# A change to a kernel

A Trainium2 kernel in raw Bass for eight cores. Each change is traced through the code before it is run; then its result is given, and at the end why.

## The inputs

From the reference program:

~~~python
D_MODEL = 1024
BATCH = 8
SEQ = 4096
DEPTH = 2
DEC_BATCH = 8
DEC_SEQ = 32
PAST_LEN = 4096
CHUNK = 64
N_EVEN = (DEPTH + 1) // 2
N_ODD = DEPTH // 2
POOL_GROUPS = 4
POOL_WINDOWS = (2, 4, 8, 16)
POOL_WIDTH = D_MODEL // 2
POOL_GROUP_DIM = POOL_WIDTH // POOL_GROUPS
POOL_HIST = max(POOL_WINDOWS) - 1
ATT_WIDTH = D_MODEL // 2
ATT_HEADS = 8
ATT_HEAD_DIM = ATT_WIDTH // ATT_HEADS
LEFT_CHUNKS = 8
BAND = LEFT_CHUNKS * CHUNK
REL_CLIP = 128
ML_WIDTH = D_MODEL
ML_HEADS = 4
ML_HEAD_DIM = ML_WIDTH // ML_HEADS
EVEN_IN = 2 * POOL_WIDTH + 4 * ATT_WIDTH
ODD_IN = 5 * ML_WIDTH + 2 * ML_HEADS
RMS_EPS = 1e-6
LN_EPS = 1e-6
def setup_inputs(seed: int = 0) -> dict:
    key = jax.random.key(seed)
    ks = jax.random.split(key, 20)
    nrm = jax.random.normal
    f32 = jnp.float32
    cache_rows = min(BAND, PAST_LEN)
    b_i = 0.1 * nrm(ks[16], (N_ODD, ML_HEADS), f32)
    b_f = jnp.linspace(3.0, 6.0, ML_HEADS, dtype=f32)[None, :] + 0.1 * nrm(ks[17], (N_ODD, ML_HEADS), f32)
    return {
        "x_prompt": nrm(ks[0], (BATCH, SEQ, D_MODEL), f32),
        "x_sample": nrm(ks[1], (DEC_BATCH, DEC_SEQ, D_MODEL), f32),
        "cache_pool": nrm(ks[2], (N_EVEN, DEC_BATCH, POOL_HIST, POOL_WIDTH), f32),
        "cache_k": nrm(ks[3], (N_EVEN, DEC_BATCH, cache_rows, ATT_HEADS, ATT_HEAD_DIM), f32),
        "cache_v": nrm(ks[4], (N_EVEN, DEC_BATCH, cache_rows, ATT_HEADS, ATT_HEAD_DIM), f32),
        "state_C": 0.05 * nrm(ks[5], (N_ODD, DEC_BATCH, ML_HEADS, ML_HEAD_DIM, ML_HEAD_DIM), f32),
        "state_n": 0.5 * jnp.abs(nrm(ks[6], (N_ODD, DEC_BATCH, ML_HEADS, ML_HEAD_DIM), f32)),
        "state_m": nrm(ks[7], (N_ODD, DEC_BATCH, ML_HEADS), f32),
        "norm_pre": 1.0 + 0.05 * nrm(ks[8], (DEPTH, D_MODEL), f32),
        "norm_post": 1.0 + 0.05 * nrm(ks[9], (DEPTH, D_MODEL), f32),
        "w_in_even": nrm(ks[10], (N_EVEN, D_MODEL, EVEN_IN), f32) * D_MODEL ** -0.5,
        "w_pool_mix": nrm(ks[11], (N_EVEN, POOL_GROUPS, POOL_GROUP_DIM, POOL_GROUP_DIM), f32) * POOL_GROUP_DIM ** -0.5,
        "pool_scale": 1.0 + 0.1 * nrm(ks[12], (N_EVEN, POOL_WIDTH), f32),
        "rel_bias": 0.5 * nrm(ks[13], (N_EVEN, ATT_HEADS, 2 * REL_CLIP + 1), f32),
        "w_out_even": nrm(ks[14], (N_EVEN, POOL_WIDTH + ATT_WIDTH, D_MODEL), f32) * (POOL_WIDTH + ATT_WIDTH) ** -0.5,
        "w_in_odd": nrm(ks[15], (N_ODD, D_MODEL, ODD_IN), f32) * D_MODEL ** -0.5,
        "b_gate_odd": jnp.concatenate([b_i, b_f], axis=-1),
        "mlstm_norm": 1.0 + 0.05 * nrm(ks[18], (N_ODD, ML_WIDTH), f32),
        "w_out_odd": nrm(ks[19], (N_ODD, ML_WIDTH, D_MODEL), f32) * ML_WIDTH ** -0.5,
    }
~~~

## The kernel

This version passes the check below. Parts that the changes do not touch are left out, as marked.

~~~python
import numpy as np
from contextlib import ExitStack
import concourse.bass as bass
import concourse.mybir as mybir
from concourse.bass_utils import run_bass_kernel_spmd
F32 = mybir.dt.float32
BF16 = mybir.dt.bfloat16
ALU = mybir.AluOpType
AF = mybir.ActivationFunctionType
AX = mybir.AxisListType
D = 1024
T = 4096
NS = 32
NMT = 8
# ... lines 15 to 30 left out
    def tick(self, *key):
        self.n += self.by
        self.marks[self.flat(key)] = self.n
        return self.sem, self.by
    def at(self, *key):
        if "second" not in self.marks:
            return self.sem, 1
        return self.sem, self.marks[self.flat(key)]
# ... lines 39 to 42 left out
    def now(self):
        return self.sem, self.n
class Seq:
# ... lines 46 to 48 left out
    def wait_ge(self, sem, value):
        if self.met.get(sem.name, 0) < value:
            self.met[sem.name] = value
            self.e.wait_ge(sem, value)
class Banks:
# ... lines 54 to 58 left out
        self.before = {}
# ... lines 60 to 62 left out
        self.before[key] = [self.held[a] for a in areas if a in self.held]
# ... lines 64 to 71 left out
    def free(self, key, sigs):
        out = []
        for k in self.before[key]:
            for name, event in self.marks.get(("emptied", self.layer, k), {}).items():
                out.append(sigs[name].at(*event))
        return out
SIGNALS = (
    "pe_hT", "pe_bank", "pe_S", "pe_pv", "pe_attT", "pe_out", "pe_kT", "pe_ro", "pe_upd", "pe_outT",
    "a_sq", "a_h", "a_bank", "a_tanh", "a_exp", "a_e4", "a_post", "a_kT", "a_m", "a_C", "a_hc", "a_ctr",
    "v_const", "v_e4", "v_hT", "v_V", "v_gate", "v_pool", "v_mix", "v_PT", "v_nrm", "v_atk", "v_att", "v_y", "v_res",
# ... lines 82 to 84 left out
LOADS = (
    "d_ident", "d_gpre", "d_const", "d_x0", "d_x1", "d_xq0", "d_xq1", "d_xq2", "d_xq3", "d_y0", "d_y1", "d_y2", "d_y3", "d_o0", "d_o1", "d_bias", "d_mask", "d_small", "d_wmix",
    "d_wV", "d_wk", "d_wu", "d_wq", "d_wgp", "d_wga", "d_wout", "d_ck", "d_cv", "d_x1s",
# ... lines 88 to 94 stand in the diff
TABLED = ((0, 2, 1), None, (2, 4, 0), (1, 4, 0), (0, 3, 0))
def parts(m, j):
    return [p for p in GROUPS[j] if m or p[0] >= 0]
def groups_of(m):
    return [(hp, j) for hp in range(4) for j in range(5) if parts(m, j)]
def l0_order(banks):
# ... lines 101 to 104 left out
    def after(n, *s):
        later.append([n, s])
# ... lines 107 to 114 left out
    def dense(item):
        kind = item[0]
        if kind == "call":
            order.extend(s for s in item[1:] if s[0] != "ld" or s[1] < 4 * NMT)
            return
        banks.ring(item)
        order.append(item)
        passed()
        if kind in ("gp", "ga"):
            after(1, "gate", *item)
        elif kind == "out":
            after(1, "y", *item[1:])
            if item[2] == 1:
                after(1, "rms", item[1])
                after(2 if item[1] >= 4 * NMT - 4 else 3, "res", item[1])
        elif kind == "mix":
            after(1, "mixed", item[1], item[2])
    def cost(item):
        return {"hT": 0.45, "mix": 0.25, "call": 0.0, "pool_p": 0.2, "s_hT": 0.3, "kTc": 0.3, "s_cpool": 0.2, "s_mix": 0.2, "s_feat": 0.9}.get(item[0], 1.73)
    def in_proj(m):
        items = []
        for j in range(4):
            items.append(("V", m, j))
            if m == NMT - 1:
                items.append(("kt", m, j))
        for kind, cs in (("k", range(4)), ("q", range(4)), ("u", range(4)), ("ga", (0, 1)), ("gp", range(4)), ("ga", (2, 3))):
            for c in cs:
                items.append((kind, m, c))
        if m + 1 < NMT:
            g = 4 * (m + 1)
            for at, what in ((("k", m, 0), (("sq", g),)), (("k", m, 2), (("sq", g + 1),)), (("q", m, 2), (("h", g), ("ld", g + 2))),
                             (("u", m, 2), (("h", g + 1), ("ld", g + 3))), (("gp", m, 1), (("sq", g + 2),)), (("gp", m, 3), (("sq", g + 3),))):
                items.insert(items.index(at) + 1, ("call",) + what)
            if m >= 0:
                items.insert(items.index(("ga", m, 2)) + 1, ("hT", g))
                items.insert(items.index(("hT", g)) + 1, ("call", ("h", g + 2), ("ld", g + 4)))
                items.insert(items.index(("ga", m, 3)) + 1, ("hT", g + 1))
                items.insert(items.index(("hT", g + 1)) + 1, ("call", ("h", g + 3), ("ld", g + 5)))
        return items
    def spread_pool(m, items):
        at = min(2, len(items))
        items.insert(at, ("call", ("pool", m)))
        for g in range(4):
            at = min(at + (2 if g < 3 else 5), len(items))
            items.insert(at, ("call", ("pooled", m, g)) + ((("hist", m),) if g == 3 and m < NMT - 1 else ()))
# ... lines 160 to 169 stand in the diff
        items.insert(items.index(("call", ("pooled", NMT - 1, 3))) + 1, ("call", ("s_ld",)))
        return items
    def round_items(r):
        items = []
        new = in_proj(r + 1) if r + 1 < NMT else []
        g0 = 4 * (r + 1)
        if new:
            n = 4 if r + 1 == NMT - 1 else 2
            early, new = new[:n], new[n:]
            if r < 0:
                items.extend([("hT", g0), ("call", ("h", g0 + 2), ("ld", g0 + 4)), ("hT", g0 + 1), ("call", ("h", g0 + 3), ("ld", g0 + 5))])
                items.extend(early)
                items.extend([("hT", g0 + 2), ("hT", g0 + 3)])
            else:
                at = early.index(("V", r + 1, 1))
                items.extend([early[0], ("hT", g0 + 2)] + early[1:at + 1] + [("hT", g0 + 3)] + early[at + 1:])
# ... lines 186 to 188 left out
        items += new
        if 0 <= r < NMT:
# ... lines 191 to 198 stand in the diff
            first = items.index(("V", r + 1, 3)) + 1 if r + 1 < NMT else 6 if r < NMT else 0
            last = items.index(("mix", r, 0)) if r < NMT else 0
            for j in range(3, -1, -1):
# ... lines 202 to 207 left out
                items[first + (last - first) * j // 4:first + (last - first) * j // 4] = [("call",) + loads, ("out", g, 0), ("out", g, 1)]
# ... lines 209 to 217 left out
    for r in range(-1, NMT):
        items = round_items(r)
# ... lines 220 to 223 left out
        def take():
            item = items.pop(0)
            while item[0] == "out" and pending and pending[0][0] < r:
# ... lines 227 to 260 left out
    items = round_items(NMT)
    for hp in range(4):
        for item in items[3 * hp:3 * hp + 3]:
# ... lines 264 to 300 left out
def l1_order(banks):
# ... lines 302 to 309 left out
    def after(n, s):
        later.append([n, s])
    def put(s):
        kind = s[0]
# ... lines 314 to 316 left out
        if kind in ("hT", "kT", "outT", "ctr", "cin"):
            banks.ring(s)
        elif kind in DENSE and s not in banks.area:
            lead(s)
        elif kind in ("S", "gT"):
# ... lines 322 to 327 left out
        if kind in DENSE:
# ... lines 329 to 360 left out
        items = [("k", c, 0), ("k", c, 1), ("o", c, 0)]
# ... lines 362 to 414 left out
        items = dense(c, pp)
        at = steps(c, p, pp, items)
# ... lines 417 to 482 left out
def build_nc(marks):
    nc = bass.Bass("TRN2", target_bir_lowering=False)
    def din(name, shape):
        return nc.dram_tensor(name, shape, F32, kind="ExternalInput").ap()
    def dout(name, shape):
        return nc.dram_tensor(name, shape, F32, kind="ExternalOutput").ap()
# ... lines 489 to 498 left out
    w0in = din("w0in", [128, 8, 3072])
# ... lines 500 to 507 left out
    w1in = din("w1in", [128, 8, 5128])
# ... lines 509 to 528 left out
    with ExitStack() as st:
        S = {n: Sig(nc, st, n, marks) for n in SIGNALS}
        S.update({n: Sig(nc, st, n, marks, 16) for n in LOADS})
        WA = st.enter_context(nc.sbuf_tensor("WA", [128, 24576], BF16))
        WB = st.enter_context(nc.sbuf_tensor("WB", [128, 24672], BF16))
        xr = st.enter_context(nc.sbuf_tensor("xr", [128, 2, D], F32))
# ... lines 535 to 537 left out
        Wg = st.enter_context(nc.sbuf_tensor("Wg", [128, 8, 36], BF16))
        gml_t = st.enter_context(nc.sbuf_tensor("gml_t", [128, 8], F32))
        bgc = st.enter_context(nc.sbuf_tensor("bgc", [36, 1], F32))
        xq = st.enter_context(nc.sbuf_tensor("xq", [128, 2, D], F32))
        hT_qT = st.enter_context(nc.sbuf_tensor("hT_qT", [128, 8, 512], BF16))
        W1 = {kind: WA[:, n * 8192:(n + 1) * 8192].rearrange("p (k f) -> p k f", k=8) for n, kind in enumerate(EARLY_W1)}
        W1.update({kind: WB[:, n * 8192:(n + 1) * 8192].rearrange("p (k f) -> p k f", k=8) for n, kind in enumerate(LATE_W1)})
        def fence(q, layer):
            for s in S.values():
                if layer == 0 and s.name in ["d_x1s", "d_y0", "d_y1", "d_y2", "d_y3"] + ["d_w1" + kind for kind in EARLY_W1 + LATE_W1]:
                    continue
                q.wait_ge(s.sem, marks.get(("fence", layer, s.name), 0))
# ... lines 550 to 552 left out
                s.layer = layer + 1
        with ExitStack() as st0:
            def sb0(name, shape, dt=F32):
# ... lines 556 to 562 stand in the diff
            kR = WB[:, 8192:14336].rearrange("p (c b t) -> p c b t", c=4, b=12)
            Vr = WB[:, 14336:20576].rearrange("p (b h d) -> p b h d", b=12, h=8)
            gaK = WB[:, 20576:24672].rearrange("p (m c t) -> p m c t", m=2, c=4)
            h = sb0("h", [128, 2, D], BF16)
            hT = hT_qT
# ... lines 568 to 574 left out
            tg = sb0("tg", [128, 2, 512])
# ... lines 576 to 578 left out
            ysb = sb0("ysb", [128, D])
            junk = sb0("junk", [128, D], BF16)
            gpost_t = sb0("gpost_t", [128, D])
# ... lines 582 to 589 left out
            pms = sb0("pms", [128, 2, 2])
            prs = sb0("prs", [128, 2, 2])
            ostg = sb0("ostg", [128, 2, 512])
# ... lines 593 to 604 stand in the diff
            Vs = h[0:NS, 1, 0:512]
            uTf = uT[:].rearrange("p g t -> p (g t)")
            biasS_sb = uTf[:, 0:1280]
# ... lines 608 to 620 left out
            def bank(key):
                return pD[:, B.area[key][0], :]
# ... lines 623 to 628 left out
            def rows(g):
                if g == 2:
                    return ostg[:].rearrange("p a f -> p (a f)")
                if g == 3:
                    return tA[:].rearrange("p a f -> p (a f)")[:, 0:D]
# ... lines 634 to 636 left out
            def w_of(kind):
                return S["d_w" + {"kt": "k", "ut": "u"}.get(kind, kind)].at(0)
            def pe0(e):
# ... lines 640 to 643 left out
                def transposes(key, src, n, nt, done):
                    need_free(key)
                    out = bank(key).bitcast(BF16).rearrange("p (k t) -> p k t", k=8)
                    for kc in range(n):
# ... lines 648 to 663 stand in the diff
                    need_free(key)
                    for kc in range(8):
                        i = e.matmul(out=bank(key)[0:nt, :], lhsT=chunk(kc), rhs=W0out[:, kc, hf * 512:(hf + 1) * 512], start=kc == 0, stop=kc == 7)
                    i.then_inc(*S["pe_out"].tick(key))
                q.wait_ge(*S["v_const"].at("identb"))
                for s in order:
                    kind = s[0]
                    if kind == "hT":
                        q.wait_ge(*S["a_h"].at(s[1]))
                        transposes(s, h[:, s[1] % 2, :], 8, 128, "pe_hT")
                    elif kind in ("u", "q", "k", "gp"):
                        m, c = s[1:]
                        q.wait_ge(*w_of(kind))
                        q.wait_ge(*S["v_hT"].at(4 * m + 3))
                        need_free(s)
                        feat(s, bank(s), kind, c, hT).then_inc(*S["pe_bank"].tick(s))
                    elif kind in ("V", "kt", "ga"):
                        m, j = s[1:]
                        q.wait_ge(*S["v_hT"].at(4 * m + j))
                        tok(s, kind, hT[:, :, j * 128:(j + 1) * 128], 128)
                    elif kind == "mix":
# ... lines 685 to 688 left out
                        e.matmul(out=bank(s), lhsT=wmixb[:, g, :], rhs=pooledT[:, g, :], start=True, stop=True).then_inc(*S["pe_bank"].tick(s))
                    elif kind == "pool_p":
# ... lines 691 to 694 left out
                        i.then_inc(*S["pe_bank"].tick(s))
# ... lines 696 to 707 left out
                    elif kind == "pv":
# ... lines 709 to 711 left out
                        q.wait_ge(*S["v_V"].at("V", m, 3))
# ... lines 713 to 742 left out
                    elif kind == "s_cpool":
# ... lines 744 to 747 left out
                        i.then_inc(*S["pe_bank"].tick(s))
                    elif kind == "s_feat":
                        q.wait_ge(*S["v_hT"].at("s"))
# ... lines 751 to 753 left out
                        i.then_inc(*S["pe_bank"].tick(s))
                    elif kind == "s_tok":
                        tok(s, s[1], hTs, NS)
                    elif kind == "s_mix":
# ... lines 758 to 761 left out
                        i.then_inc(*S["pe_bank"].tick(s))
                    elif kind == "s_qk":
                        hp = s[1]
                        q.wait_ge(*S["a_bank"].at("kTc", 3))
                        q.wait_ge(*S["a_bank"].at("s_feat", "q"))
                        q.wait_ge(*S["a_bank"].at("s_feat", "k"))
# ... lines 768 to 798 left out
            def act0(e):
                q = Seq(e)
                def from_bank(key, out, src):
                    q.wait_ge(*S["pe_bank"].at(key))
# ... lines 803 to 814 left out
                for s in order:
# ... lines 816 to 828 left out
                    elif kind == "h":
                        g = s[1]
                        q.wait_ge(*S["g_rs"].at(g))
                        if g >= 2:
                            q.wait_ge(*S["pe_hT"].at("hT", g - 2))
                        e.activation(out=h[:, g % 2, :], in_=rows(g), func=AF.Copy, scale=rs[:, g:g + 1]).then_inc(*S["a_h"].tick(g))
                    elif kind == "u":
                        m, c = s[1:]
                        q.wait_ge(*(S["g_u"].at(m - 1) if m else S["g_set"].at("uT")))
                        from_bank(s, uT[:, c, 16:528], bank(s))
                    elif kind == "q":
# ... lines 840 to 842 left out
                        from_bank(s, qT[:, m % 2, c, :], bank(s))
                    elif kind == "k":
# ... lines 845 to 848 left out
                        from_bank(s, kR[:, c, b0:b0 + 4, :].rearrange("p b t -> p (b t)"), bank(s))
                    elif kind in ("gp", "ga"):
                        q.wait_ge(*S["pe_bank"].at(s))
                        slot = tanh_slot(s)
                        if tanh_before(s, 2) is not None:
                            q.wait_ge(*S["v_gate"].at(tanh_before(s, 2)))
                        e.activation(out=tg[:, slot, :], in_=bank(s), func=AF.Tanh, scale=0.5).then_inc(*S["a_tanh"].tick(s))
                    elif kind == "V" and s[1] == NMT - 1:
                        q.wait_ge(*S["v_V"].at(s))
                        if s[2]:
                            q.wait_ge(*S["d_o0"].at("v", s[2] - 1))
                        from_bank(s, ostg[:, 0, :], bank(s))
                    elif kind == "kt":
                        if s[2]:
# ... lines 863 to 869 stand in the diff
                        b = ex_slot[s[1:]]
                        q.wait_ge(*S["pe_S"].at(s[1:]))
                        if ex_prev[s[1:]] is not None:
# ... lines 873 to 877 left out
                        square_out(s, 128 if s[1] != "s" else NS, s[1] % 2 if s[1] != "s" else 0)
                    elif kind == "s_x":
                        q.wait_ge(*S["d_x0"].at("s"))
# ... lines 881 to 887 stand in the diff
                        e.activation(out=ES.rearrange("p h d q -> p (h d q)"), in_=biasS_sb, func=AF.Exp).then_inc(*S["a_e4"].tick("s"))
                    elif kind == "kTc":
                        q.wait_ge(*S["pe_hT"].at(s))
                        src = bank(s).bitcast(BF16).rearrange("p (k t) -> p k t", k=8)[:, 0:4, :]
                        e.copy(out=kR[:, :, 8 + s[1], :], in_=src).then_inc(*S["a_bank"].tick(s))
                        B.emptied(s, S["a_bank"], *s)
                    elif kind == "s_cpool":
# ... lines 895 to 901 stand in the diff
                            q.wait_ge(*S["pe_bank"].at(s))
                            e.activation(out=tgs[:, 0 if s[1] == "gp" else 1, :, :], in_=src, func=AF.Tanh, scale=0.5).then_inc(*S["a_tanh"].tick(s))
                    elif kind == "s_tok":
# ... lines 905 to 913 stand in the diff
                    elif kind == "s_qk":
                        hp = s[1]
# ... lines 916 to 922 left out
            tanhs = [s for s in order if s[0] in ("gp", "ga")]
# ... lines 924 to 928 left out
            def dve0(e):
                q = Seq(e)
                def pool(m):
                    q.wait_ge(*(S["a_bank"].at("u", m, 3) if m != "s" else S["a_bank"].at("s_feat", "u")))
                    if m == "s":
                        q.wait_ge(*S["a_bank"].at("s_cpool"))
                        q.wait_ge(*S["pe_bank"].at("mix", NMT - 1, 3))
                    elif m:
                        q.wait_ge(*S["pe_bank"].at("mix", m - 1, 3))
                def pooled(m, g, ut, n, first):
                    w = POOLW[g]
                    last = ut[:, g, :]
# ... lines 941 to 959 left out
                def norm(m, hp):
# ... lines 961 to 963 left out
                    q.wait_ge(*S["v_gate"].at("ga", m, 3))
# ... lines 965 to 975 left out
                def norm_s(hp):
                    q.wait_ge(*S["pe_pv"].at("s", hp))
                    e.reciprocal(out=rrs, in_=pDn[:, 0:NS]).then_inc(*S["v_nrm"].tick("rc", "s", hp))
                    q.wait_ge(*S["v_nrm"].now())
                    e.tensor_tensor(out=rrs, in0=rrs, in1=gaTs[:, hp, :], op=ALU.mult).then_inc(*S["v_nrm"].tick("rg", "s", hp))
# ... lines 981 to 983 left out
                    e.tensor_tensor(out=mixedT[:, 4 + hp, 0:NS], in0=pN[:, 0:NS], in1=rrs, op=ALU.mult).then_inc(*S["v_att"].tick("s", hp))
# ... lines 985 to 1003 left out
                def gate(s):
# ... lines 1005 to 1014 left out
                    e.scalar_tensor_tensor(out=out, in0=tg[:, tanh_slot(s), :], scalar=1.0, in1=bank(s), op0=ALU.add,
                                           op1=ALU.mult).then_inc(*S["v_gate"].tick(s))
                    B.emptied(s, S["v_gate"], *s)
                def hT_out(key, out, nt, *ev):
                    q.wait_ge(*S["pe_hT"].at(key))
                    src = bank(key).bitcast(BF16).rearrange("p (k t) -> p k t", k=8)[:, :, 0:nt]
                    e.tensor_tensor(out=out, in0=src, in1=gpre_t[:, 0, :].unsqueeze(2).to_broadcast([128, 8, nt]), op=ALU.mult).then_inc(*S["v_hT"].tick(*ev))
                    B.emptied(key, S["v_hT"], *ev)
                e4_done = False
                for s in order:
# ... lines 1025 to 1037 left out
                    elif kind == "V":
                        m, j = s[1:]
                        q.wait_ge(*S["pe_bank"].at(s))
                        if m >= 3:
                            q.wait_ge(*S["pe_pv"].at(m - 2, 3, 4))
                        e.tensor_copy(out=Vr[:, (4 * m + j) % 12, :, 0:64], in_=bank(s).rearrange("p (h d) -> p h d", d=64)).then_inc(*S["v_V"].tick(s))
# ... lines 1044 to 1051 left out
                    elif kind == "mixed":
                        m, g = s[1:]
                        key = ("mix", m, g)
                        q.wait_ge(*S["pe_bank"].at(key))
                        q.wait_ge(*S["v_gate"].at("gp", m, 3))
# ... lines 1057 to 1077 left out
                    elif kind == "attT":
# ... lines 1079 to 1082 left out
                        e.tensor_copy(out=mixedT[:, att_chunk(m, hp), :], in_=bank(s).bitcast(BF16)[:, 0:512]).then_inc(*S["v_att"].tick(m, hp))
                        B.emptied(s, S["v_att"], m, hp)
                    elif kind == "res":
# ... lines 1086 to 1091 left out
                            q.wait_ge(*S["d_xq%d" % res_at(g)].at(g))
                        e.scalar_tensor_tensor(out=x, in0=ysb[0:nt, :], scalar=prs[0:nt, par, 1:2], in1=x, op0=ALU.mult,
                                               op1=ALU.add).then_inc(*S["v_res"].tick(g))
# ... lines 1095 to 1101 stand in the diff
                        q.wait_ge(*S["v_nrm"].at("rg", NMT - 2, 3))
                        src = bank(s)[:, 0:4 * NS].rearrange("p (c t) -> p c t", c=4)
                        e.scalar_tensor_tensor(out=gpTs if s[1] == "gp" else gaTs, in0=tgs[:, 0 if s[1] == "gp" else 1, :, :], scalar=1.0, in1=src,
                                               op0=ALU.add, op1=ALU.mult).then_inc(*S["v_gate"].tick(s))
                        B.emptied(s, S["v_gate"], *s)
                    elif kind == "s_tok" and s[1] == "V":
                        q.wait_ge(*S["pe_bank"].at(s))
                        e.tensor_copy(out=Vs, in_=bank(s)[0:NS, :]).then_inc(*S["v_V"].tick("s"))
                    elif kind == "s_pool":
                        pool("s")
                    elif kind == "s_pooled":
                        pooled("s", s[1], uTs, NS, False)
                    elif kind == "s_mix":
                        q.wait_ge(*S["pe_bank"].at(s))
                        q.wait_ge(*S["v_gate"].at("s_feat", "gp"))
                        q.wait_ge(*S["pe_out"].at("out", 4 * NMT - 5, 1))
                        for g in range(4):
                            i = e.scalar_tensor_tensor(out=mixTs[:, g, :], in0=bank(s)[:, g * NS:(g + 1) * NS], scalar=pscale_t[:, g:g + 1],
# ... lines 1120 to 1131 left out
                    elif kind == "s_pv":
                        q.wait_ge(*S["v_gate"].at("s_feat", "ga"))
                        norm_s(s[1])
                fence(q, 0)
            def pool0(e):
                q = Seq(e)
                def sums(m, g, ut, n, steps):
                    q.wait_ge(*(S["a_bank"].at("u", m, 3) if m != "s" else S["a_bank"].at("s_feat", "u")))
# ... lines 1140 to 1162 left out
                def post(g, nt, par):
# ... lines 1164 to 1168 left out
                    q.wait_ge(*S["g_prs"].now())
                    before = g - 2 if g != "s" else 4 * NMT - 2
# ... lines 1171 to 1182 stand in the diff
                        e.memset(Vr[:, :, :, 64:65], 2.0).then_inc(*S["g_set"].tick("Vr"))
                e.dma_start(out=W0out[:], in_=w0out).then_inc(*S["d_wout"].tick(0))
                e.dma_start(out=wmixb[:], in_=wmix).then_inc(*S["d_wmix"].tick(0))
                for s in order:
                    if s[0] == "sq":
                        rstd(s[1], 128, s[1])
                    elif s == ("pool", 2):
# ... lines 1190 to 1192 left out
                        e.dma_start(out=Wg[:, :, 0:4], in_=w1in[:, :, 5124:5128]).then_inc(*S["d_w1g"].tick(0))
                        e.dma_start(out=Wg[:, :, 32:36], in_=w1in[:, :, 5120:5124]).then_inc(*S["d_w1g"].tick(1))
# ... lines 1195 to 1209 left out
                    elif s[0] == "s_x":
# ... lines 1211 to 1213 left out
                    elif s[0] == "s_cv":
                        q.wait_ge(*S["pe_pv"].at(NMT - 2, 3, 4))
# ... lines 1216 to 1224 stand in the diff
                        e.dma_start(out=W1["q"], in_=w1in[:, :, W1_COL["q"]:W1_COL["q"] + D]).then_inc(*S["d_w1q"].tick(0))
                    elif s == ("late_w1", "v"):
# ... lines 1227 to 1229 left out
                        e.dma_start(out=W1["v"], in_=w1in[:, :, W1_COL["v"]:W1_COL["v"] + D]).then_inc(*S["d_w1v"].tick(0))
                        e.dma_start(out=W1["out"], in_=w1out).then_inc(*S["d_w1out"].tick(0))
                    elif s[0] == "s_pool":
                        sums("s", 2, uTs, NS, range(3))
                    elif s == ("s_pooled", 2):
                        sums("s", 3, uTs, NS, range(4))
# ... lines 1236 to 1238 left out
            def sp0(e):
                q = Seq(e)
                for s in order:
# ... lines 1242 to 1250 left out
                    if kind == "V" and s[1] == 0 and s[2] == 0:
                        for dst, src in ((pscale_t[:], pscale), (corr_t, corr), (gpost_t[:], gpost[:, 0, :])):
                            e.dma_start(out=dst, in_=src).then_inc(*S["d_const"].tick("all"))
# ... lines 1254 to 1258 left out
                    elif kind == "pool" and s[1] == 2:
                        for dst, src in ((bgc[0:4, :], bgate[0:1, 4:8].rearrange("a k -> k a")), (bgc[32:36, :], bgate[0:1, 0:4].rearrange("a k -> k a")),
                                         (gml_t[:], gmlT)):
                            e.dma_start(out=dst, in_=src).then_inc(*S["d_c1"].tick("consts"))
                    elif kind == "V" and s[1] == NMT - 1:
                        j = s[2]
                        q.wait_ge(*S["a_bank"].at(s))
                        e.dma_start(out=o_v_p[j * 128:(j + 1) * 128, :], in_=ostg[:, 0, :]).then_inc(*S["d_o0"].tick("v", j))
                    elif kind == "kt":
# ... lines 1268 to 1270 left out
                    elif kind == "pool_p":
                        q.wait_ge(*S["a_bank"].at(s))
                        e.dma_start(out=o_pool_p, in_=ostg[0:15, 0, :]).then_inc(*S["d_o0"].tick("pool_p"))
                    elif kind == "xq":
# ... lines 1275 to 1277 left out
                        elif g in (4 * NMT - 6, 4 * NMT - 5):
                            q.wait_ge(*S["pe_bank"].at("ga", NMT - 1, 3))
                        else:
                            q.wait_ge(*S["d_y%d" % res_at(g)].at(g - 2 if g < 4 * NMT - 4 else g - 4))
                        e.dma_start(out=res_rows(g), in_=xp[g * 128:(g + 1) * 128, :]).then_inc(*S["d_xq%d" % res_at(g)].tick(g))
                    elif kind == "res" and s[1] != "s":
# ... lines 1284 to 1290 stand in the diff
                        q.wait_ge(*S["pe_hT"].at("kTc", 3))
                        q.wait_ge(*S["d_y0"].at(0))
                        e.dma_start(out=xr[:, 1, :], in_=x1d[0:128, :]).then_inc(*S["d_x11"].tick(0))
                    elif kind == "s_ld":
                        q.wait_ge(*S["v_pool"].at(NMT - 1, 3))
                        q.wait_ge(*S["g_sum"].at(NMT - 1, 3))
                        q.wait_ge(*S["pe_bank"].at("pool_p", NMT - 1, 0))
                        e.dma_start(out=tA[0:15, 0, 0:512], in_=cpool).then_inc(*S["d_bias"].tick("cpool"))
                        e.dma_start(out=biasS_sb, in_=biasS.rearrange("p h d q -> p (h d q)")).then_inc(*S["d_bias"].tick("s"))
                    elif kind == "s_tok":
                        which = s[1]
                        q.wait_ge(*S["a_bank"].at(s))
                        if which == "ut":
                            e.dma_start(out=o_pool_s, in_=ostg[17:32, 0, :]).then_inc(*S["d_o0"].tick("pool_s"))
                        elif which == "kt":
                            e.dma_start(out=o_k_s, in_=ostg[0:NS, 1, :]).then_inc(*S["d_o1"].tick("k_s"))
                        else:
                            e.dma_start(out=o_v_s, in_=ostg[0:NS, 0, :]).then_inc(*S["d_o0"].tick("v_s"))
                    elif kind == "res":
# ... lines 1310 to 1319 left out
        with ExitStack() as st1:
            def sb1(name, shape, dt=F32):
                return st1.enter_context(nc.sbuf_tensor(name, shape, dt))
            def ps1(name, shape, dt=F32):
                return st1.enter_context(nc.psum_tensor(name, shape, dt))
            h = sb1("h1", [128, 2, D], BF16)
            hT = sb1("hT1", [128, 8, 512], BF16)
# ... lines 1327 to 1390 left out
            def pe1(e):
# ... lines 1392 to 1401 left out
                def project(s, half):
                    kind = s[0]
                    if half == 0:
# ... lines 1405 to 1408 left out
                        else:
                            q.wait_ge(*S["v_hT"].at("l1", tile_chunks(s[1])[-1] if kind in ("q", "gate") else s[1]))
                            q.wait_ge(*(S["d_w1g"].in_layer(0, 1) if kind == "gate" else S["d_w1" + kind].in_layer(0, 0)))
                    for kc in range(4 * half, 4 * half + 4):
                        if kind == "q":
                            n = 4 * 128 if s[1] != "s" else NS
                            out, lhs, rhs = ring(s)[:, 0:n], W1["q"][:, kc, s[2] * 128:(s[2] + 1) * 128], hT[:, kc, 0:n]
                        elif kind == "gate":
                            n = 4 * 128 if s[1] != "s" else NS
                            out, lhs, rhs = ring(s)[0:36, 0:n], Wg[:, kc, :], hT[:, kc, 0:n]
                        else:
                            nt = rows_of(s[1])
                            t0 = in_tile(s[1]) * 128
                            lhs = outT[:, kc, 0:nt] if kind == "out" else hT[:, kc, t0:t0 + nt]
                            out, rhs = ring(s)[0:nt, :], W1[kind][:, kc, s[2] * 512:(s[2] + 1) * 512]
                        i = e.matmul(out=out, lhsT=lhs, rhs=rhs, start=kc == 0, stop=kc == 7)
                    if half == 1:
                        i.then_inc(*S["pe_bank"].tick(s))
                for s in order1:
# ... lines 1428 to 1492 left out
                    elif kind == "cin":
# ... lines 1494 to 1503 left out
                        i.then_inc(*S["pe_bank"].tick(s))
                    elif kind == "ctr":
# ... lines 1506 to 1515 left out
                        i.then_inc(*S["pe_bank"].tick(s))
                fence(q, 1)
            def act1(e):
                q = Seq(e)
                def from_bank(key, out, src, scale=1.0):
                    q.wait_ge(*S["pe_bank"].at(key))
                    e.activation(out=out, in_=src, func=AF.Copy, scale=scale).then_inc(*S["a_bank"].tick(key))
                    B1.emptied(key, S["a_bank"], *key)
                for s in order1:
# ... lines 1525 to 1534 left out
                    elif kind == "h":
# ... lines 1536 to 1538 left out
                        if back(c, 2) is not None:
                            q.wait_ge(*S["pe_hT"].at("hT", back(c, 2)))
# ... lines 1541 to 1564 left out
                    elif kind in ("o", "z"):
                        c, hf = s[1:]
                        nt = rows_of(c)
                        q.wait_ge(*S["pe_bank"].at(s))
# ... lines 1569 to 1616 left out
                    elif kind == "out":
                        c, hf = s[1:]
                        nt = rows_of(c)
                        q.wait_ge(*S["pe_bank"].at(s))
# ... lines 1621 to 1624 left out
                    elif kind == "ctr":
                        which, n = s[1:]
                        q.wait_ge(*S["pe_bank"].at(s))
# ... lines 1628 to 1639 left out
            def dve1(e):
# ... lines 1641 to 1644 left out
                for s in order1:
# ... lines 1646 to 1650 left out
                    if kind == "hT":
# ... lines 1652 to 1654 left out
                        q.wait_ge(*S["pe_hT"].at(s))
                        scaled_T(s, S["v_hT"], hT[:, :, t0:t0 + nt], nt, gpre_t[:, 1, :], "l1", c)
                    elif kind == "g1":
                        r = s[1]
                        n = 512 if r != "s" else NS
                        q.wait_ge(*S["pe_bank"].at("gate", r))
# ... lines 1661 to 1719 left out
                    elif kind == "v":
# ... lines 1721 to 1723 left out
                        q.wait_ge(*S["pe_bank"].at(s))
# ... lines 1725 to 1727 left out
                        e.tensor_tensor(out=wv[0:nt, sl3(c), 2 * hf:2 * hf + 2, 0:256], in0=ring(s)[0:nt, :].rearrange("p (h k) -> p h k", h=2),
                                        in1=G[:, 2 * hf:2 * hf + 2].unsqueeze(2).to_broadcast([nt, 2, 256]), op=ALU.mult).then_inc(*S["v_wv"].tick("bank", c, hf))
                        B1.emptied(s, S["v_wv"], "bank", c, hf)
                        e.tensor_copy(out=wv[0:nt, sl3(c), 2 * hf:2 * hf + 2, 256], in_=G[:, 2 * hf:2 * hf + 2]).then_inc(*S["v_wv"].tick(c, hf))
                    elif kind == "tz":
# ... lines 1733 to 1736 left out
                        e.scalar_tensor_tensor(out=tz[0:nt, hf, :], in0=tz[0:nt, hf, :], scalar=1.0, in1=ring(key)[0:nt, :], op0=ALU.add,
                                               op1=ALU.mult).then_inc(*S["v_gate"].tick(key))
                        B1.emptied(key, S["v_gate"], *key)
                    elif kind == "sg":
                        c, hf = s[1:]
                        nt = rows_of(c)
                        q.wait_ge(*S["v_gate"].at("z", c, hf))
# ... lines 1744 to 1796 left out
                    elif kind == "outT":
# ... lines 1798 to 1801 left out
                        if back(c, 1) is not None:
                            q.wait_ge(*S["pe_bank"].at("out", back(c, 1), 1))
# ... lines 1804 to 1833 left out
                    elif kind == "cin":
                        n = s[1]
                        q.wait_ge(*S["pe_bank"].at(s))
# ... lines 1837 to 1842 left out
            def pool1(e):
# ... lines 1844 to 1847 left out
                for s in order1:
# ... lines 1849 to 1877 left out
                    elif kind == "zero":
                        q.wait_ge(*S["pe_bank"].at("ctr", "s", 4))
                        e.memset(Cf[:], 0.0).then_inc(*S["g_zero"].tick(0))
                fence(q, 1)
            def sp1(e):
                q = Seq(e)
                for s in order1:
# ... lines 1885 to 1902 left out
                    elif kind == "xq":
# ... lines 1904 to 1907 left out
                        else:
                            q.wait_ge(*S["pe_bank"].at("cin", 4))
# ... lines 1910 to 1913 left out
                    elif kind == "res":
# ... lines 1915 to 1917 left out
                        dst = ys if c == "s" else yp[c * 128:(c + 1) * 128, :]
                        e.dma_start(out=dst, in_=xq[0:nt, sl2(c), :]).then_inc(*S["d_y%d" % sl2(c)].tick("l1", c))
# ... lines 1920 to 1965 left out
def kernel(x_prompt, x_sample, cache_pool, cache_k, cache_v, state_C, state_n, state_m,
# ... lines 1967 to 1999 left out
    res = run_bass_kernel_spmd(nc, in_maps, core_ids=list(range(8)))
# ... lines 2001 to 2004 left out
    pool_p = gather("pool_p", (15, 512))[None]
    k_p = gather("k_p", (512, 8, 64))[None]; v_p = gather("v_p", (512, 8, 64))[None]
    C_p = gather("C_p", (4, 256, 256))[None]; n_p = gather("n_p", (4, 256))[None]; m_p = gather("m_p", (4,))[None]
    pool_s = gather("pool_s", (15, 512))[None]
# ... lines 2009 to 2011 left out
~~~

## The check

Each version is built for the chip and then run in the instruction-level simulator with its race detector on. The run must end, and the outputs must be finite and agree with the reference within bounds. A version can fail by a data race, a semaphore race, a deadlock, NaN or inf, wrong values, a read of memory that it has not written, or a refusal by the build. The simulator fills memory that was never written with NaN and refuses most reads of bytes that still belong to an earlier tile. The race detector takes semaphore waits and drains, with what follows from them, as order. Queue order serves between TensorE's matmuls and transposes, except in the row-tile case below; on another engine it does not order a compute instruction's write after an earlier compute instruction's read, whatever the distance. It also counts as data races, when nothing orders them, two engines on one PSUM bank and 32-partition quadrant, reads included; two matmuls from different row tiles of one tiling mode into one bank and quadrant; and two Pool instructions in which different Q7 cores both read or both write the same 16 partitions, the cores being counted from each operand's start partition. A wait on an engine's compute instruction covers its earlier compute instructions. Most reads of SBUF or PSUM bytes last written under another tensor's name are refused, padding included.

## Change 1, to the kernel above

~~~diff
--- before.py
+++ after.py
@@ -88,7 +88,7 @@
     "d_c1", "d_x10", "d_x11", "d_ctr0", "d_ctr1", "d_n", "d_w1g", "d_w1k", "d_w1o", "d_w1z", "d_w1v", "d_w1q", "d_w1out",
 )
 W0_COL = {"u": 0, "q": 512, "k": 1024, "V": 1536, "gp": 2048, "ga": 2560}
-EARLY_W1 = ("k", "o", "z")
+EARLY_W1 = ("o", "k", "z")
 LATE_W1 = ("q", "v", "out")
 W1_COL = {"q": 0, "k": 1024, "v": 2048, "o": 3072, "z": 4096}
 GROUPS = (((0, 0, 4),), ((-1, 0, 4),), ((-2, 0, 3), (3, 3, 4)), ((-3, 0, 2), (2, 2, 4)), ((-4, 0, 1), (1, 1, 4)))
@@ -160,10 +160,7 @@
             if g == 3:
                 items.insert(at - 3, ("call", ("sums3b", m)))
     def sample_items():
-        items = [("pool_p", NMT - 1, 0), ("s_hT",)] + [("s_feat", kind) for kind in ("q", "k", "u", "ga", "gp")]
-        items.append(("call", ("s_cv",)))
-        items += [("s_tok", kind) for kind in ("ut", "kt", "V")]
-        items.append(("call", ("early_w1",)))
+        items = [("pool_p", NMT - 1, 0), ("s_feat", "ga"), ("s_feat", "gp"), ("call", ("s_cv",)), ("call", ("early_w1", "z"))]
         items += [("kTc", blk) for blk in range(4)]
         items.append(("call", ("x1_0",)))
         spread_pool(NMT - 1, items)
@@ -191,8 +188,18 @@
             for g in range(4):
                 at = items.index((("u", r + 1, 2), ("u", r + 1, 3), ("ga", r + 1, 0), ("ga", r + 1, 1))[g]) + 1 if r + 1 < NMT else len(items)
                 items.insert(at, ("mix", r, g))
+        if r == NMT - 3:
+            items.append(("call", ("s_xl",)))
         if r == NMT - 2:
-            items.insert(len(items) - 3, ("call", ("s_x",)))
+            items.insert(items.index(("kt", r + 1, 2)) + 1, ("call", ("s_x",)))
+            items.insert(items.index(("k", r + 1, 0)), ("call", ("s_h",)))
+            items.insert(items.index(("k", r + 1, 1)) + 1, ("s_hT",))
+            at = items.index(("k", r + 1, 3)) + 1
+            items[at:at] = [("s_tok", "V"), ("s_feat", "k"), ("s_tok", "kt")]
+            items.insert(items.index(("q", r + 1, 1)) + 1, ("call", ("early_w1", "k")))
+            at = items.index(("u", r + 1, 3)) + 1
+            items[at:at] = [("s_feat", "q"), ("s_feat", "u"), ("s_tok", "ut")]
+            items.insert(items.index(("gp", r + 1, 1)) + 1, ("call", ("early_w1", "o")))
         if r == NMT - 1:
             items = sample_items() + items
         if r >= 1:
@@ -556,7 +563,7 @@
                 return st0.enter_context(nc.sbuf_tensor(name, shape, dt))
             def ps0(name, shape, dt=F32):
                 return st0.enter_context(nc.psum_tensor(name, shape, dt))
-            W0 = WA[:].rearrange("p (k f) -> p k f", k=8)
+            W0 = {kind: WA[:, 8 * co:8 * co + 4096].rearrange("p (k f) -> p k f", k=8) for kind, co in W0_COL.items()}
             W0out = sb0("W0out", [128, 8, D], BF16)
             E4 = WB[:, 0:4096].rearrange("p (h d q) -> p h d q", h=8, d=4)
             qT = WB[:, 4096:8192].rearrange("p (m c t) -> p m c t", m=2, c=4)
@@ -593,12 +600,13 @@
             xqx = hT[:].rearrange("p k t -> p (k t)").bitcast(F32).rearrange("p (a f) -> p a f", a=2)
             biasf = xq[:].rearrange("p a (h d q) -> p (a h) d q", d=2, q=128)
             maskf = ysb[:, 0:256].rearrange("p (d q) -> p d q", d=2)
-            hTs = tg[:, 0, 0:128].bitcast(BF16).rearrange("p (k t) -> p k t", k=8)
-            uTs = tg[:, 0, 128:320].rearrange("p (g t) -> p g t", g=4)
-            qTs = tg[:, 0, 320:384].bitcast(BF16).rearrange("p (g t) -> p g t", g=4)
-            kTs = tg[:, 0, 384:448].bitcast(BF16).rearrange("p (g t) -> p g t", g=4)
-            tgs = tg[:, 1, 0:256].rearrange("p (k g t) -> p k g t", k=2, g=4)
-            rrs = tg[:, 1, 256:288]
+            hTs = h[:, 1, 512:768].rearrange("p (k t) -> p k t", k=8)
+            qTs = h[:, 1, 768:896].rearrange("p (g t) -> p g t", g=4)
+            kTs = h[:, 1, 896:1024].rearrange("p (g t) -> p g t", g=4)
+            hf0 = h[:, 0, :].bitcast(F32)
+            uTs = hf0[:, 0:192].rearrange("p (g t) -> p g t", g=4)
+            tgs = hf0[:, 192:448].rearrange("p (k g t) -> p k g t", k=2, g=4)
+            rrs = hf0[:, 448:480]
             gaTs = gaK[:, 0, 0, 0:4 * NS].rearrange("p (c t) -> p c t", c=4)
             gpTs = gaK[:, 0, 1, 0:4 * NS].rearrange("p (c t) -> p c t", c=4)
             mixTs = mixedT[:, 4:8, NS:2 * NS]
@@ -648,16 +656,15 @@
                         i = e.transpose(out=out[:, kc, 0:nt], in_=src[:, kc * 128:(kc + 1) * 128], identity=identb[0:nt, 0:nt])
                     i.then_inc(*S[done].tick(key))
                 def feat(key, out, kind, c, rhs):
-                    co = W0_COL[kind] + c * 128
                     for kc in range(8):
-                        i = e.matmul(out=out, lhsT=W0[:, kc, co:co + 128], rhs=rhs[:, kc, :], start=kc == 0, stop=kc == 7)
+                        i = e.matmul(out=out, lhsT=W0[kind][:, kc, c * 128:(c + 1) * 128], rhs=rhs[:, kc, :], start=kc == 0, stop=kc == 7)
                     return i
                 def tok(key, kind, lhs, nt):
-                    co = W0_COL[{"kt": "k", "ut": "u"}.get(kind, kind)]
+                    w = W0[{"kt": "k", "ut": "u"}.get(kind, kind)]
                     q.wait_ge(*w_of(kind))
                     need_free(key)
                     for kc in range(8):
-                        i = e.matmul(out=bank(key)[0:nt, :], lhsT=lhs[:, kc, :], rhs=W0[:, kc, co:co + 512], start=kc == 0, stop=kc == 7)
+                        i = e.matmul(out=bank(key)[0:nt, :], lhsT=lhs[:, kc, :], rhs=w[:, kc, :], start=kc == 0, stop=kc == 7)
                     i.then_inc(*S["pe_bank"].tick(key))
                 def out_proj(key, hf, chunk, nt):
                     q.wait_ge(*w_of("out"))
@@ -863,7 +870,7 @@
                             q.wait_ge(*S["d_o1"].at("k", s[2] - 1))
                         from_bank(s, ostg[:, 1, :], bank(s))
                     elif kind == "pool_p":
-                        q.wait_ge(*S["d_o0"].at("v", 3))
+                        q.wait_ge(*S["d_o0"].at("pool_s"))
                         from_bank(s, ostg[0:15, 0, :], bank(s)[0:15, :])
                     elif kind == "qk":
                         m, hp, j = s[1:]
@@ -881,7 +888,9 @@
                         q.wait_ge(*S["a_sq"].now())
                         q.wait_ge(*S["a_post"].now())
                         e.activation(out=junk[0:NS, :], in_=xr[0:NS, 0, :], func=AF.Square, scale=1.0 / 32.0, accum_out=ms[0:NS, 32:33]).then_inc(*S["a_sq"].tick("s"))
+                    elif kind == "s_h":
                         q.wait_ge(*S["g_rs"].at("s"))
+                        q.wait_ge(*S["pe_hT"].at("hT", 4 * NMT - 2))
                         e.activation(out=h[0:NS, 0, :], in_=xr[0:NS, 0, :], func=AF.Copy, scale=rs[0:NS, 32:33]).then_inc(*S["a_h"].tick("s"))
                     elif kind == "s_es":
                         q.wait_ge(*S["d_bias"].at("s"))
@@ -895,7 +904,7 @@
                         from_bank(s, uTs[:, :, 1:16], bank(s)[:, 0:64].rearrange("p (g t) -> p g t", g=4)[:, :, 0:15])
                     elif kind == "s_feat":
                         src = bank(s)[:, 0:4 * NS].rearrange("p (c t) -> p c t", c=4)
-                        q.wait_ge(*S["v_gate"].at("ga", NMT - 1, 3))
+                        q.wait_ge(*S["v_hT"].at("s"))
                         if s[1] in ("u", "q", "k"):
                             from_bank(s, {"u": uTs[:, :, 16:48], "q": qTs[:, :, :], "k": kTs[:, :, :]}[s[1]], src)
                         else:
@@ -905,9 +914,9 @@
                         which = s[1]
                         if which == "V":
                             q.wait_ge(*S["v_V"].at("s"))
-                            q.wait_ge(*S["d_o0"].at("pool_s"))
+                            q.wait_ge(*S["d_o0"].at("v", 3))
                         elif which == "ut":
-                            q.wait_ge(*S["d_o0"].at("pool_p"))
+                            q.wait_ge(*S["d_o0"].at("v_s"))
                         else:
                             q.wait_ge(*S["d_o1"].at("k", 3))
                         from_bank(s, ostg[0:NS, 1 if which == "kt" else 0, :], bank(s)[0:NS, :])
@@ -1095,7 +1104,6 @@
                     elif kind == "y":
                         y(s[1], s[2], 128 if s[1] != "s" else NS)
                     elif kind == "s_hT":
-                        q.wait_ge(*S["v_gate"].now())
                         hT_out(s, hTs[:, :, :], NS, "s")
                     elif kind == "s_feat" and s[1] in ("gp", "ga"):
                         q.wait_ge(*S["a_tanh"].at(s))
@@ -1171,12 +1179,10 @@
                     if before >= 0:
                         q.wait_ge(*S["v_res"].at(before))
                     e.tensor_tensor(out=prs[0:nt, par, 1:2], in0=prs[0:nt, par, 0:1], in1=nhalf[0:nt, :], op=ALU.pow).then_inc(*S["g_prs"].tick(g))
-                def load_w(name, dst, cols):
-                    e.dma_start(out=W0[:, :, cols], in_=dst).then_inc(*S[name].tick(0))
                 e.memset(nhalf[:], -0.5).then_inc(*S["g_set"].tick("nhalf"))
                 for kind in ("V", "k", "q", "u", "gp", "ga"):
                     co = W0_COL[kind]
-                    e.dma_start(out=W0[:, :, co:co + 512], in_=w0in[:, :, co:co + 512]).then_inc(*S["d_w" + kind].tick(0))
+                    e.dma_start(out=W0[kind], in_=w0in[:, :, co:co + 512]).then_inc(*S["d_w" + kind].tick(0))
                     if kind == "V":
                         e.memset(uT[:, :, 0:16], 0.0).then_inc(*S["g_set"].tick("uT"))
                         e.memset(twos[:], 2.0).then_inc(*S["g_set"].tick("twos"))
@@ -1216,9 +1222,9 @@
                         for blk in range(4):
                             e.dma_start(out=Vr[:, 8 + blk, :, 0:64], in_=cv[blk * 128:(blk + 1) * 128, :].rearrange("p (h d) -> p h d", d=64)).then_inc(*S["d_cv"].tick(0))
                     elif s[0] == "early_w1":
-                        q.wait_ge(*S["pe_bank"].at("s_tok", "V"))
-                        for kind in EARLY_W1:
-                            e.dma_start(out=W1[kind], in_=w1in[:, :, W1_COL[kind]:W1_COL[kind] + D]).then_inc(*S["d_w1" + kind].tick(0))
+                        kind = s[1]
+                        q.wait_ge(*S["pe_bank"].at(*{"k": ("s_tok", "kt"), "o": ("s_tok", "ut"), "z": ("s_feat", "gp")}[kind]))
+                        e.dma_start(out=W1[kind], in_=w1in[:, :, W1_COL[kind]:W1_COL[kind] + D]).then_inc(*S["d_w1" + kind].tick(0))
                     elif s == ("late_w1", "q"):
                         q.wait_ge(*S["pe_S"].at(gs_all[-1]))
                         q.wait_ge(*S["v_PT"].at(gs_all[-1]))
@@ -1284,7 +1290,7 @@
                         g = s[1]
                         q.wait_ge(*S["v_res"].at(g))
                         e.dma_start(out=x1d[g * 128:(g + 1) * 128, :], in_=res_rows(g)).then_inc(*S["d_y%d" % res_at(g)].tick(g))
-                    elif kind == "s_x":
+                    elif kind == "s_xl":
                         q.wait_ge(*S["a_h"].at(4 * NMT - 2))
                         e.dma_start(out=xr[0:NS, 0, :], in_=xs).then_inc(*S["d_x0"].tick("s"))
                     elif kind == "x1_0":
~~~

### Trace

1. Hunks in order.
- `EARLY_W1` becomes ("o","k","z"), so W1 o/k/z sit at WA 0/8192/16384.
- `sample_items` keeps pool_p, s_feat ga, s_feat gp, s_cv, early_w1 z, four kTc and x1_0.
- Round 5 gains call `s_xl`. Round 6 has s_x moved earlier and gains s_h, s_hT, s_tok V, s_feat k, s_tok kt, early_w1 k, s_feat q, s_feat u, s_tok ut and early_w1 o.
- `W0` becomes a dict of contiguous 4096-column blocks of WA.
- hTs, qTs, kTs, uTs, tgs and rrs move from tg into h.
- feat, tok and the W0 loads index the dict; `load_w` goes.
- The d_o0 waits of pool_p, s_tok V and s_tok ut are re-chained.
- ACT s_x splits into s_x and s_h, the latter with a pe_hT wait.
- ACT s_feat waits v_hT "s" instead of v_gate. DVE s_hT loses `v_gate.now()`.
- early_w1 issues one load per call; the SP load of xs moves to s_xl.

2. WA layout. With co = 0, 512, 1024, 1536, 2048, 2560, the W0 blocks are u 0:4096, q 4096:8192, k 8192:12288, V 12288:16384, gp 16384:20480, ga 20480:24576. W1 o covers u and q, k covers k and V, z covers gp and ga.
- Load k waits pe_bank of ("s_tok","kt"). Round 6 has all V and kt of tile 7, then k 0..3, then s_tok V, s_feat k, s_tok kt. Nothing later reads k or V.
- Load o waits ("s_tok","ut"), which follows q 0..3, u 0..3, s_feat q and s_feat u.
- Load z waits ("s_feat","gp"), which follows s_feat ga and every tile-7 gp and ga.
- Does pool_p still read W0 u after load o? `s_ld` waits pe_bank of pool_p before it overwrites uT, which points to a read of uT. Its body is left out and has no diff hunk, while any old `W0[:, ...]` index would fail on a dict. All three loads close.

3. Round 6 list. For r = 6, n = 4, so early is V0, kt0, V1, kt1, with hT 30 and hT 31 placed inside. After `items += new` come V2, kt2, V3, kt3, k0... Every `items.index` key exists: (kt,7,2), (k,7,0), (k,7,1), (k,7,3), (q,7,1), (u,7,3), (gp,7,1). Calls for h 30 and h 31 come from in_proj(6), in round 5, ahead of `s_xl`.

4. xs load. SP waits `a_h.at(4*NMT-2)`, which is h 30, the last reader of x 30 in xr slot 0; its square came earlier on ACT. ACT s_x waits d_x0 "s". Pool's s_x branch comes at the same entry, and s_h waits g_rs "s". s_h writes h[0:32,0,:] after pe_hT of hT 30, the last PE reader of that slot. Closed.

5. h aliases. Slot 1 is 1024 bf16: Vs 0:512, hTs 512:768, qTs 768:896, kTs 896:1024, exact and disjoint. Slot 0 as fp32 is 512 wide: uTs 0:192, tgs 192:448, rrs 448:480.
- DVE writes hTs after `pe_hT.at(key)` for s_hT, which on PE follows hT 31, the last reader of slot 1.
- ACT writes uTs, qTs, kTs and tgs after `v_hT.at("s")`. DVE reached that only after PE had transposed slot 0. So the new wait replaces the v_gate wait, whose tg bytes are no longer touched.
- rrs is written by DVE, which already waited for that pe_hT.
- Column 0 of uTs is written neither by s_cpool (1:16) nor by s_feat (16:48). It holds old h bytes, written under the same tensor name on all partitions and finite as fp32.

6. Output staging. Slot 0 of ostg: s_tok V waits d_o0 ("v",3), s_tok ut waits v_s, pool_p waits pool_s. The order list has V, ut, pool_p, and SP issues each store after the matching a_bank. No two d_o0 transfers are in flight together. Slot 1: kt waits ("k",3). Closed.

7. s_tok V first among the hTs readers. `tok` waits only `w_of(kind)` and `need_free(key)`, and its branch is `tok(s, s[1], hTs, NS)`. Formerly s_feat q, which waits `v_hT.at("s")`, stood ahead. What now orders s_tok V behind DVE's write of hTs? k 2 and k 3 wait only v_hT 31, an earlier tick. That leaves need_free.
- The out insertion, before any hidden insert, spans 18 entries from kt3 to mix 0. j = 1 lands at 18*1//4 = 4, just ahead of s_hT. The ring order is out0, out1, s_hT, k2, k3, s_tok V.
- Two dense banks: k3 takes s_hT's bank and waits v_hT "s". Three: s_tok V takes it. Four: s_tok V takes out1's. Its y is queued by `after(1, ...)`, so it appears to come behind s_hT in DVE's order, and a wait on it covers s_hT.
- Five or more without attT items between: out0's y precedes s_hT, and nothing printed covers the read.
The ring size stands in left-out lines. PSUM has eight 2 KiB banks per the Trainium skill's PSUM page, and scores, pN and pDn need some. A small ring is plausible, so this remains a possible race rather than a shown one.

8. s_feat ga moved from sixth to second. DVE waits `v_nrm.at("rg", NMT - 2, 3)` there, since gaTs lies in gaK slot 0, tile 6's. If norm(6,3) were listed later on DVE, that would be a self-deadlock. `while item[0] == "out" and pending and pending[0][0] < r` shows that tile-6 groups can carry over into round 7. Where their norm falls is in left-out lines; pool_p comes before it. Leaving ga and gp in round 7 fits this dependence but does not prove it.

9. kTc has moved earlier too. It writes kR blocks 8..11, tile 5's keys, which tile 6 reads. ACT waits pe_hT of kTc, so every S of tile 6 that precedes it on PE is covered. The emission of the remaining groups is again left out. s_cv is guarded by `pe_pv.at(NMT - 2, 3, 4)`.

10. Round 7 placement. Ten sample items: pool at 2, pooled at 4, 6, 8, 13, sums3b at 10, all within the list. `("call", ("pooled", 7, 3))` exists for the s_ld insert. The mixes follow, so each pooled precedes its mix.

11. PSUM sharing. s_tok V is read by DVE and then by ACT, which waits v_V "s" first. s_feat gp/ga is read by ACT and then by DVE, after a_tanh. Both bank orders hold.

12. Weighing. No certain fault on the printed lines. The riskiest access is s_tok V's read of hTs, held by bank reuse through need_free for rings of two to four banks; next is the norm(6,3) order. A pass is expected, with a race as the first alternative and a deadlock as the second.

Verdict before the run: it passes the check (chance of passing: 66 in 100).

### Result

The version failed with a data race.

~~~text
RaceCondition: Single-core race (core 0)
READ(ysb) without proper synchronization with prior op WRITE(ysb) which is DVE instruction #559, but this READ is only synchronized with DVE instructions through #557.
Prior Instruction I-8083 : DVE TensorTensor out=[dt.float32@ysb_set:[[1024, 128], [1, 512]]] in=[dt.float32@pD_set:[[2048, 128], [1, 512]], dt.float32@gpost_t_set:[[1024, 128], [1, 512]]] op=AluOpType.mult  update:S[s_v_y]++1
Current Instruction I-8093 : DVE TensorScalarPtr out=[dt.float32@xq_set:[[2048, 128], [1, 1024]]] in=[dt.float32@ysb_set:[[1024, 128], [1, 1024]], dt.float32@prs_set+1:[[4, 128], [1, 1]], dt.float32@xq_set:[[2048, 128], [1, 1024]]] op0=AluOpType.mult reverse0=False op1=AluOpType.add reverse1=False apply_transpose=False is_tensor_scalar_addr=False is_scalar_tensor_tensor=True is_tensor_tensor_scan=False negate_second_output=False  update:S[s_v_res]++1
~~~

## Trying a fix

DVE's residual step reads all 1024 columns of `ysb`, but DVE #559 has just rewritten columns 0:512; the waits reach only #557. The read has `prs_set+1`, so an even tile: likely `res` 24 behind `y(25, 0)`. The shortened `sample_items` sets this off. Assuming the left-out lines add nothing, `spread_pool` and `s_ld` make 17 entries before `("mix", 7, 0)`, so the outs go in before entries 6, 8, 11 and 14. Entries 6 and 7 are the calls `pooled` 1 and `early_w1` z, which run no `passed()`. So `("out", 25, 0)` directly follows `("out", 24, 1)`. `y(25, 0)` comes two dense items later, `res` 24 three. A repair must put `res` first. Re-spacing by entry count stays fragile among calls; tile 7, whose outs are adjacent, already uses delay 2, so tile 6 takes it too.

~~~diff
--- before.py
+++ after.py
@@ -127,5 +127,5 @@
             if item[2] == 1:
                 after(1, "rms", item[1])
-                after(2 if item[1] >= 4 * NMT - 4 else 3, "res", item[1])
+                after(2 if item[1] >= 4 * NMT - 8 else 3, "res", item[1])
         elif kind == "mix":
             after(1, "mixed", item[1], item[2])
~~~

With delay 2, `res` 24 and `y(25, 0)` fall due at the same dense item, and `res` was queued first, as for tile 7. The next pair has one dense item between, so `res` 25 comes earlier still. The risk is the order in which the left-out `passed()` emits entries due together, and a fault in the moved sample work that this race hid. No semaphore or buffer is added, so a pass is more likely than not. Chance of passing: 70 in 100.

The patched version passed the check.

The patched version passed but was not run on a chip. The pass bears out that `res` 24 has to precede `y(25, 0)`. How `passed()` emits entries due together stands in left-out lines, so that part of the try stays inferred. The patch cures the fault by order of instructions, adds no wait, and keeps all of change 1. Spacing by list entries, calls included, remains at `(last - first) * j // 4`.

## Why change 1 failed

The rule comes from the code and the message: `ysb` is one `[128, D]` buffer, so `res` of a group must precede the next group's `y` on DVE.

Before the change, round 7 had 18 entries between `first` and `last`, which put two dense items, `s_feat` u and `s_feat` ga, between the first two `out` pairs. With them the delay of 3 ran out in time.

A chip would be harmed: the overwriting instruction stands earlier in VectorE's strict FIFO, so `res` 24 would read group 25's values in columns 0 to 511 of `ysb` (not run).

The trace in hindsight. Step 10 fell short: "Ten sample items: pool at 2, pooled at 4, 6, 8, 13". Those positions recount correctly, but the step placed only the pool calls and never the `out` pairs. Step 7 applied the division by four to round 6 only; the same arithmetic with `6 if r < NMT` and the shorter list would have shown the first two pairs of round 7 with no dense item between them.

Step 12's "No certain fault on the printed lines" is too mild: those lines already give the adjacent pairs beside a delay of 3, although the body of `passed()` is left out. Step 7's doubt about `s_tok` V reading `hTs`, and those of steps 8 and 9, concern lines that the patched version leaves as they are; the simulator raised nothing there. Step 7's 18 entries recount correctly if the pool calls, whose insertion in round 6 is left out, are not counted.

To carry over. When a change removes or moves items in a list whose other entries are placed by fractions of its length and released after a count of dense items, recompute the spacing in every round whose list changes, counting only dense items, and check that each release still precedes the next write of its single buffer.
